# A change to a kernel

A Trainium2 kernel in raw Bass. Each change is traced through the code before it is run; then its result is given, and at the end why.

## The inputs

From the reference program:

~~~python
D_MODEL = 1024
BATCH = 1
SEQ = 1024
DEPTH = 1
CHUNK = 64
Q_BLOCK = 128
MEM_LEN = 256
NORM_EPS = 1e-6
MIX_WIDTH = D_MODEL
MLA_WIDTH = MIX_WIDTH // 2
RWKV_WIDTH = MIX_WIDTH - MLA_WIDTH
MLA_HEADS = 8
MLA_V_DIM = MLA_WIDTH // MLA_HEADS
MLA_NOPE_DIM = MLA_V_DIM
MLA_ROPE_DIM = MLA_NOPE_DIM // 2
MLA_Q_RANK = 3 * D_MODEL // 16
MLA_KV_RANK = D_MODEL // 8
ROPE_THETA = 10000.0
RWKV_HEAD = 64
RWKV_HEADS = RWKV_WIDTH // RWKV_HEAD
DECAY_RANK = 32
ICL_RANK = 32
GATE_RANK = 96
VRES_RANK = 32
GN_EPS = 64e-5
CA_HEADS = 4
CA_HEAD_DIM = D_MODEL // CA_HEADS
D_FF = 4 * D_MODEL
MLA_COLS = MLA_Q_RANK + MLA_KV_RANK + MLA_ROPE_DIM
RWKV_COLS0 = 3 * RWKV_WIDTH + DECAY_RANK + ICL_RANK + GATE_RANK
RWKV_COLS = RWKV_COLS0 + VRES_RANK
IN_COLS0 = MLA_COLS + RWKV_COLS0
IN_COLS = MLA_COLS + RWKV_COLS
kernel_name = "hybrid_mla_rwkv7_stream_encoder"
~~~

The reference program's inputs, by name, type and shape:

~~~text
x: float32 [1, 1024, 1024]
mem: float32 [1, 256, 1024]
positions: int32 [1, 1024]
mix_norm: float32 [1, 1024]
w_in_first: float32 [1024, 2048]
w_in_rest: float32 [0, 1024, 2080]
shift_mu_first: float32 [1696]
shift_mu_rest: float32 [0, 1728]
mla_q_norm: float32 [1, 192]
mla_w_uq: float32 [1, 192, 768]
mla_kv_norm: float32 [1, 128]
mla_w_ukv: float32 [1, 128, 1024]
mla_out_norm: float32 [1, 512]
rwkv_w0: float32 [1, 512]
rwkv_w2: float32 [1, 32, 512]
rwkv_a0: float32 [1, 512]
rwkv_a2: float32 [1, 32, 512]
rwkv_g2: float32 [1, 96, 512]
rwkv_v0: float32 [0, 512]
rwkv_v2: float32 [0, 32, 512]
rwkv_k_k: float32 [1, 512]
rwkv_k_a: float32 [1, 512]
rwkv_r_k: float32 [1, 8, 64]
rwkv_ln_w: float32 [1, 512]
rwkv_ln_b: float32 [1, 512]
w_out: float32 [1, 1024, 1024]
ca_norm: float32 [1, 1024]
mem_norm: float32 [1024]
ca_wq: float32 [1, 1024, 1024]
ca_wkv: float32 [1, 1024, 2048]
ca_wo: float32 [1, 1024, 1024]
mlp_norm: float32 [1, 1024]
mlp_w_up: float32 [1, 1024, 4096]
mlp_w_down: float32 [1, 4096, 1024]
final_norm: float32 [1024]
~~~

## The kernel

This version passes the check below. Parts that the changes do not touch are left out, as marked.

~~~python
from contextlib import ExitStack
import math
import numpy as np
import concourse.bass as bass
from concourse import mybir
F32 = mybir.dt.float32
F32R = mybir.dt.float32r
I32 = mybir.dt.int32
ACT = mybir.ActivationFunctionType
ALU = mybir.AluOpType
AX_X = mybir.AxisListType.X
P = 128
D = 1024
S = 1024
KT = D // P
NW = S // P
HALF = 512
MEM = 256
CH = 64
NC = S // CH
HD = 64
BLK = 16
LEVELS = 2
# ... lines 24 to 27 left out
PAIRS = 4
# ... lines 29 to 37 left out
T_CQ, T_CQWA, T_CKV, T_GK, T_R, T_K, T_V = 0, 1, 2, 3, 4, 8, 12
# ... lines 39 to 42 left out
C_ID, C_MS, C_ML, C_BQ, C_SEL, C_E1, C_E2, C_BO, C_BM, C_RA, C_RB = (
# ... lines 44 to 46 left out
NCON = 1942
SPARE = 1280
# ... lines 49 to 96 left out
SLOTS = 44
# ... lines 98 to 118 left out
        self.sem, self.names, self.n = semaphore, names, len(names)
# ... lines 120 to 124 left out
    def one(self, name):
        assert self.names[self.next % self.n] == name, (self.names[self.next % self.n], name)
        self.next += 1
        return 1
def build(nc, x_t, mem_t, pos, wall, vecs, con_d, headw, wv_d, lora_d, out_t):
    with ExitStack() as ctx:
# ... lines 131 to 143 left out
        proj, hid, sbx, memr = overlay(("proj", [P, 16, S], F32), ("hid", [P, KT, 2, S], F32R),
# ... lines 145 to 148 left out
        con = sb("con", [P, NCON + SPARE])
# ... lines 150 to 162 left out
        PS = ctx.enter_context(nc.psum_tensor("PS", [P, 8, HALF], F32))
        def two(b):
            return PS[:, b:b + 2, :].rearrange("p a n -> p (a n)")
        def win(w):
            return slice(P * w, P * w + P)
# ... lines 168 to 195 left out
        rAL = [hs_[:, t:t + S].rearrange("p (w h n) -> p w h n", w=NW, h=2) for t in (0, 3072)]
        rXX = [hs_[:, t:t + 2048].rearrange("p (a w h n) -> p a w h n", a=2, w=NW, h=2) for t in (1024, 5120)]
        rQ = [sc_w[:, P * n:P * n + P].rearrange("p (h n) -> p h n", h=2) for n in range(2)]
# ... lines 199 to 207 left out
        rST = tmp[:, :, :].rearrange("p a (c h n) -> p (a c) h n", h=2, n=HD)
# ... lines 209 to 215 left out
        def chunk(c):
            return slice(CH * c, CH * c + CH)
# ... lines 218 to 386 left out
        P_POOL = Steps(sem("prep_pool"), each(["rt", "kh", "bh"]))
        O_PE = Steps(sem("post_pe"), each(["vs0", "vs1", "lg0", "lg1"]))
        O_ACT = Steps(sem("post_act"), each(["ysq", "vl0", "vl1", "vf"]))
# ... lines 390 to 404 stand in the diff
                l_pe += [f"mn{v}" for v in ab]
                l_pool += [f"dg{v}" for v in ab]
                l_dve += [f"mt{p}_{g}"]
                for k in range(4):
                    c = 4 * g + k
                    if c < NC - 1:
                        l_dve += [f"st{p}_{c}"]
# ... lines 412 to 418 stand in the diff
                        l_act += [f"y{ab[k // 2]}"]
                    if more and k >= 2:
                        l_act += [f"{x}{nx[k - 2]}" for x in ("ag", "bk", "vz")]
                if more:
                    l_pe += [f"akv{v}" for v in nx]
                    l_act += [f"akv{v}" for v in nx]
        L_PE, L_ACT, L_DVE, L_POOL = (Steps(sem("loop_pe"), l_pe), Steps(sem("loop_act"), l_act),
# ... lines 426 to 431 stand in the diff
                return ()
            if i < 9:
                return ((0,), (1,), (2,), (3, 4), (5, 6), (7, 8, 9), (10, 11), (12, 13, 14), (15, 16, 17))[i]
# ... lines 435 to 448 left out
        STEPS = (MP_ACT, MP_DVE, MP_PE, M_PE, M_ACT, M_DVE, M_POOL, P_PE, P_ACT, P_DVE, P_POOL, O_PE, O_ACT, O_DVE,
                 L_PE, L_ACT, L_DVE, L_POOL, C_PE, C_ACT, C_DVE, W_SUM, X_SUM, EV)
        block = ctx.enter_context(nc.Block())
        @block.sync
        def _(sp):
# ... lines 454 to 462 left out
            sp.dma_start(con[:, 0:NCON], con_d).then_inc(con_loaded, 16)
# ... lines 464 to 482 left out
            sp.dma_start(posi, pos.broadcast_to([P, S])).then_inc(pos_loaded, 16)
# ... lines 484 to 512 left out
            def inverse(n):
# ... lines 514 to 519 left out
                if n >= 2:
                    sp.wait_ge(L_PE.sem, L_PE.at(f"pg{n - 2}_{NW - 1}", -1))
# ... lines 522 to 542 left out
            sp.wait_ge(L_PE.sem, L_PE.at(f"tok2_{NW - 1}", -1))
# ... lines 544 to 548 left out
            def loop_read(name):
                sp.wait_ge(L_PE.sem, L_PE.at(name, -1))
# ... lines 551 to 619 left out
        def _(pool):
# ... lines 621 to 636 left out
            nc.gpsimd.memset(step[:, 0:S:CH], 0.0).then_inc(step_made, 1)
            split_weights(U_IN, 10)
            def pair_norm(p):
# ... lines 640 to 644 left out
                nc.gpsimd.tensor_tensor(mFac, mSq, con[:, C_NH:C_NH + 16], ALU.pow).then_inc(
                    M_POOL.sem, M_POOL.one(f"pw{p}"))
            def prep(n, s):
                i = n % 2
                wt = rW.rearrange("p (c t) -> p c t", c=NC)[:, :, CH - 1:CH].broadcast_to([P, NC, CH])
                if s == 17:
                    pool.wait_ge(P_ACT.sem, P_ACT.at(f"W_{n}", -1))
                    if n >= 2:
                        pool.wait_ge(L_PE.sem, L_PE.at(f"ry{n - 2}_{NW - 1}", -1))
# ... lines 654 to 665 left out
            def value_split(u):
                high, low = v_homes[u]
                pool.wait_ge(mv_loaded[u], 16)
                if u == 0:
                    pool.wait_ge(L_PE.sem, L_PE.at(f"tok2_{NW - 1}", -1))
                if u == 1:
                    pool.wait_ge(xn_ready, KT + 3)
                if u == 2:
                    pool.wait_ge(L_PE.sem, L_PE.at(f"tok3_{NW - 1}", -1))
# ... lines 675 to 684 left out
            for p in range(PAIRS):
# ... lines 686 to 688 left out
                if p == PAIRS - 2:
                    for s in range(SLOTS):
                        prep(0, s)
            for p in range(PAIRS):
                for g in range(NW // 2):
                    for k in range(2):
                        w, i = 2 * g + k, k
                        if w >= 2:
                            pool.wait_ge(L_DVE.sem, L_DVE.at(f"mt{p}_{w // 2 - 1}", -1))
                        elif p >= 1:
                            pool.wait_ge(L_DVE.sem, L_DVE.at(f"mt{p - 1}_{NW // 2 - 1}", -1))
                        if w == 0:
                            pool.wait_ge(P_ACT.sem, P_ACT.at(f"wt1_{p}", -1))
                            pool.wait_ge(rp_dve, RP_SET)
                        nc.gpsimd.tensor_tensor(
                            rDg[0:HD, 256 * i:256 * i + 256].rearrange("p (c h n) -> p c h n", c=2, h=2),
# ... lines 705 to 712 stand in the diff
            pool.wait_ge(L_PE.sem, L_PE.at(f"y{PAIRS - 1}_{NC - 1}", -1))
            split_weights(U_OUT, 10)
            for u in range(K_EARLY, KT):
# ... lines 716 to 725 left out
            for g in range(SLOT_END):
# ... lines 727 to 734 left out
                elif n and part == P1:
# ... lines 736 to 749 left out
        def _(pe):
# ... lines 751 to 849 left out
            def m_at(st, name):
                pe.wait_ge(st.sem, st.at(name, -1))
# ... lines 852 to 953 left out
            def r_at(st, name):
                pe.wait_ge(st.sem, st.at(name, -1))
# ... lines 956 to 959 left out
            def prep(n, s):
                i, wa, sem_ = n % 2, slice(64, P), P_PE.sem
                def one(name):
                    return P_PE.one(f"{name}_{n}")
# ... lines 964 to 1001 left out
                if s == BONUS:
                    r_at(P_DVE, f"rk_{n}")
                    block_sums(0, C_BO, proj[:, T_R + n, :], 7).then_inc(sem_, one("rk0"))
                if s == BONUS + 1:
                    r_at(P_DVE, f"bv0_{n}")
                    block_sums(1, C_BO, proj[:, T_R + n, :], 7).then_inc(sem_, one("rk1"))
            def post(m, s):
                y, sem_ = proj[:, T_R + m, :], O_PE.sem
                def one(name):
                    return O_PE.one(f"{name}_{m}")
# ... lines 1012 to 1019 left out
                if s == 16:
                    r_at(O_ACT, f"vl1_{m}")
                    pe.wait_ge(gate_loaded, 16 * (m + 1))
                    low_rank(lora_g[m % 2][0:96], slice(0, 96), T_GK, 6, 0).then_inc(sem_, one("lg0"))
                if s == 17:
                    if m < PAIRS - 1:
                        r_at(O_DVE, f"out0_{m}")
                    low_rank(lora_g[m % 2][0:96], slice(0, 96), T_GK, 6 if m < PAIRS - 1 else 0, 1).then_inc(sem_, one("lg1"))
            def scores(p, w):
# ... lines 1029 to 1033 left out
                if w % 2:
                    r_at(L_DVE, f"sc{p}_{w - 1}")
                elif w >= 2:
                    r_at(L_DVE, f"mt{p}_{w // 2 - 1}")
                elif p >= 1:
                    r_at(L_DVE, f"mt{p - 1}_{NW // 2 - 1}")
                for h, c in ((0, 0), (1, 1), (0, 1), (1, 0)):
                    rows = slice(HD * h, HD * h + HD)
                    nc.tensor.matmul(PS[chunk(c), h, 0:CH], rB[i][rows, win(w)][:, chunk(c)], rAR[i][rows, w, 1, chunk(c)],
                                     start=True, stop=True)
                    last = nc.tensor.matmul(PS[chunk(c), h, CH:3 * CH].rearrange("p (a n) -> p a n", a=2),
                                            proj[rows, T_K + p, win(w)][:, chunk(c)], rAR[i][rows, w, :, chunk(c)],
                                            start=True, stop=True)
                last.then_inc(L_PE.sem, L_PE.one(f"sc{p}_{w}"))
            def tokens(p, w):
# ... lines 1049 to 1051 left out
                r_at(L_DVE, f"sc{p}_{w + 1 - w % 2}")
                nc.tensor.transpose(PS[:, b, 0:P], rAR[i][:, w, 0, :], ident)
                nc.tensor.transpose(PS[:, b, P:2 * P], rBh[i][:, win(w)], ident)
                nc.tensor.transpose(PS[:, b, 2 * P:3 * P], rKh[i][:, win(w)], ident)
                nc.tensor.matmul(PS[:, b, 3 * P:4 * P], proj[:, T_V + p, win(w)], con[:, C_CV:C_CV + P],
                                 start=True, stop=True).then_inc(
                    L_PE.sem, L_PE.one(f"tok{p}_{w}"))
            def a_v(p, w):
                s = w % 2
                r_at(L_ACT, f"vz{p}_{w}")
                for h in range(2):
                    for c in range(2):
                        last = nc.tensor.matmul(PS[chunk(c), s, HD * h:HD * h + HD], rSC[s][chunk(c), h, 1, :],
                                                rVZ[s][chunk(c), h, HD:P], start=True, stop=True)
                last.then_inc(L_PE.sem, L_PE.one(f"akv{p}_{w}"))
            def double_q(lv, p, w):
# ... lines 1068 to 1106 stand in the diff
                                                rAG[s][chunk(c), h, :], start=True, stop=True)
                last.then_inc(L_PE.sem, L_PE.one(f"pg{p}_{w}"))
# ... lines 1109 to 1114 stand in the diff
                    def to_y(c):
                        return PS[HD:P, 2 + 2 * s + c, CH * h:CH * h + CH]
                    def from_b(c, to, cols):
                        nc.tensor.matmul(to, rPG[s][chunk(c), h, cols], rSC[s][chunk(c), h, 0, :], start=True, stop=False)
                    def from_k(c):
                        nc.tensor.matmul(to_y(c), rVZ[s][chunk(c), h, HD:P], rSC[s][chunk(c), h, 2, :], start=False, stop=True)
                    from_b(0, to_r(0), slice(0, HD))
                    from_b(1, to_y(1), slice(HD, P))
                    from_b(1, to_r(1), slice(0, HD))
                    from_b(0, to_y(0), slice(HD, P))
                    from_k(0)
                    from_k(1)
                    for c in range(2):
                        last = nc.tensor.matmul(to_r(c), con[:, C_SEL + CH * h:C_SEL + CH * h + CH],
                                                rAR[p % 2][:, w, 1, chunk(c)], start=False, stop=True)
                last.then_inc(L_PE.sem, L_PE.one(f"ry{p}_{w}"))
            def carry(p, w):
                s = w % 2
                for h in range(2):
                    hc = slice(HD * h, HD * h + HD)
                    to = slice(P * s + HD * h, P * s + HD * h + HD)
                    def take(c, cols, left, k, start, stop):
                        return nc.tensor.matmul(PS[cols, c, to], left[chunk(c), h, cols], rBK[s][chunk(c), k, hc],
                                                start=start, stop=stop)
                    low, high = slice(0, HD), slice(HD, P)
# ... lines 1140 to 1145 left out
                last.then_inc(L_PE.sem, L_PE.one(f"mn{p}_{w}"))
            def state(p, c):
                s = c // 2 % 2
                r_at(L_DVE, f"mt{p}_{c // 4}")
                r_at(L_ACT, f"ry{p}_{c // 2}")
                if c >= 1:
                    r_at(L_DVE, f"st{p}_{c - 1}")
                mt = rMT[:, 256 * s:256 * s + 256].rearrange("p (c h n) -> p c h n", c=2, h=2)
                for h in range(2):
                    last = nc.tensor.matmul(PS[0:HD, 2 + 2 * s, HD * h:HD * h + HD], mt[:, c % 2, h, :],
                                            rST[:, c, h, :], start=True, stop=True)
                last.then_inc(L_PE.sem, L_PE.one(f"st{p}_{c}"))
            def outputs(p, c):
                w = c // 2
                s = w % 2
                r_at(L_ACT, f"ry{p}_{w}")
                if c >= 1:
                    r_at(L_DVE, f"st{p}_{c - 1}")
                cc = slice(CH * (c % 2), CH * (c % 2) + CH)
                for h in range(2):
                    last = nc.tensor.matmul(PS[HD * h:HD * h + HD, 3 + 2 * s, cc], rST[:, c, h, :],
# ... lines 1167 to 1172 stand in the diff
                    attention_end(s)
                if p < PAIRS - 1:
                    prep(p + 1, s)
                elif s == 9:
                    memory_sums()
            def memory_sums():
                r_at(P_DVE, f"bv1_{PAIRS - 1}")
                for kt in range(KT):
                    pe.wait_ge(mm_act, kt // 4 + 1)
                    last = nc.tensor.matmul(PS[:, 7, 0:MEM], con[:, C_ONE:C_ONE + 1].broadcast_to([P, P]),
# ... lines 1183 to 1185 left out
            def memory_values(u):
                high, low = v_homes[u % 3]
                if u < V_EARLY:
                    pe.wait_ge(mv_first_rest, u + 1)
                else:
                    pe.wait_ge(mv_rest, u - V_EARLY + 1)
                pe.wait_ge(mn_rest, u // 2 + 1)
                if u == 0:
                    pe.wait_ge(mm_act, 3)
                    r_at(L_ACT, f"y{PAIRS - 1}_{NW - 2}")
                    r_at(L_DVE, f"st{PAIRS - 1}_{NC - 2}")
                for t in range(2):
                    for a, w in ((0, high), (0, low), (1, high)):
                        for half in range(2):
                            last = nc.tensor.matmul(PS[:, V_BANKS[t][half], :], memn(u, a)[:, win(t)], w[:, halves(half)],
                                                    start=(u == 0 and a == 0 and w is high), stop=(u == KT - 1 and a == 1))
                last.then_inc(mv_done, 1)
            def memory_keys(u):
# ... lines 1204 to 1210 left out
                for kt in range(KT):
                    for w, b in ((high, 0), (high, 1), (low, 0)):
                        last = nc.tensor.matmul(PS[:, 6 + u % 2, 0:MEM], w[:, win(kt)], memn(kt, b),
# ... lines 1214 to 1254 left out
                    if stage is scores and w or stage is tokens and not w:
                        keep_busy(2 + w, 2 * P)
                    stage(0, w)
# ... lines 1258 to 1274 stand in the diff
                        beside(p, t + 4 + k)
                    for k in range(4):
                        c = 4 * g + k
                        if k == 0:
                            outputs(p, c)
                        if c < NC - 1:
# ... lines 1281 to 1289 stand in the diff
            for u, s in enumerate((6, 7, 16, 17)):
                memory_values(u)
                post(PAIRS - 1, s)
# ... lines 1293 to 1308 left out
            def c_at(st, name):
                pe.wait_ge(st.sem, st.at(name, -1))
            def cscores(g):
# ... lines 1312 to 1316 left out
                for w in range(2):
                    for k in range(2):
                        last = nc.tensor.matmul(PS[:, 4 + g % 2, MEM * w:MEM * w + MEM], cQ[:, 2 * a + k, win(2 * j + w)],
# ... lines 1320 to 1418 left out
        def _(act):
# ... lines 1420 to 1424 left out
            def heads(n):
                for kt in range(KT):
                    act.wait_ge(scaled, KT * n + kt + 1)
                    nc.scalar.copy(xn[:, kt, 0, :], tmp[:, kt % 2, :]).then_inc(head_ready, 1)
# ... lines 1429 to 1446 left out
            nc.scalar.activation(mCos, mT[1], ACT.Sin, bias=con[:, C_PI2:C_PI2 + 1], scale=-1.0).then_inc(
                MP_ACT.sem, MP_ACT.one("cos"))
            act.wait_ge(acc_free, T_CQ + 3)
            nc.scalar.activation(mQ, proj[:, T_CQ, :], ACT.Square).then_inc(MP_ACT.sem, MP_ACT.one("sq1"))
            act.wait_ge(acc_free, T_CQWA + 3)
            nc.scalar.activation(mK[0:HD], proj[0:HD, T_CQWA, :], ACT.Square).then_inc(MP_ACT.sem, MP_ACT.one("sq2"))
            act.wait_ge(acc_free, T_CKV + 3)
            nc.scalar.activation(mP[0], proj[:, T_CKV, :], ACT.Square).then_inc(MP_ACT.sem, MP_ACT.one("sq3"))
            def latent_factor(bank, name, rows, dst):
                act.wait_ge(MP_PE.sem, MP_PE.at(f"s{name}", -1))
                nc.scalar.activation(dst, two(bank), ACT.Ln, bias=con[:, C_EPS:C_EPS + 1], scale=1.0 / rows).then_inc(
# ... lines 1458 to 1463 left out
            nc.scalar.activation(proj[64:96, T_CQWA, :], proj[64:96, T_CQWA, :], ACT.Tanh).then_inc(rp_act, 1)
            act.wait_ge(acc_free, T_GK + 3)
            nc.scalar.activation(proj[0:96, T_GK, :], proj[0:96, T_GK, :], ACT.Tanh, scale=0.5).then_inc(rp_act, 1)
            act.wait_ge(MP_DVE.sem, MP_DVE.at("kr", -1))
            act.wait_ge(MP_DVE.sem, MP_DVE.at("cq1", -1))
            nc.scalar.copy(cq_upper, proj[0:HD, T_CQWA, HALF:S]).then_inc(MP_ACT.sem, MP_ACT.one("cqu"))
            def m_at(st, name):
                act.wait_ge(st.sem, st.at(name, -1))
            def keys(h):
                m_at(M_PE, f"kp{h}")
                nc.scalar.copy(mK[0:HD, 0:HALF], PS[0:HD, 2, :])
                nc.scalar.copy(mK[0:HD, HALF:S], PS[HD:P, 3, :]).then_inc(M_ACT.sem, M_ACT.one(f"k{h}"))
            def values(p):
                m_at(M_PE, f"vp{p}")
                nc.scalar.copy(mV.rearrange("p w n -> p (w n)"), two(4)).then_inc(M_ACT.sem, M_ACT.one(f"v{p}"))
# ... lines 1479 to 1488 left out
            def turned(h, q):
# ... lines 1490 to 1494 left out
                nc.scalar.copy(mPT[q % 2][:, 0:P * (q + 1)], two(4)[:, 0:P * (q + 1)]).then_inc(
                    M_ACT.sem, M_ACT.one(f"t{h}_{q}"))
            def keep_other(h, j):
# ... lines 1498 to 1502 left out
                nc.scalar.copy(mO[h // 2 % 2][own, n * j:n * j + n], PS[other, 6, 0:n]).then_inc(
# ... lines 1504 to 1507 left out
            def r_at(st, name):
                act.wait_ge(st.sem, st.at(name, -1))
            def prep(n, s):
                i, sem_ = n % 2, P_ACT.sem
                def one(name):
                    return P_ACT.one(f"{name}_{n}")
# ... lines 1514 to 1523 left out
                if s == 5:
                    r_at(P_DVE, f"kk_{n}")
                    if n >= 2:
                        r_at(L_PE, f"tok{n - 2}_{NW - 1}")
                    nc.scalar.activation(rBh[i], rKK, ACT.Square).then_inc(sem_, one("kksq"))
                if s in (6, 7):
                    r_at(P_PE, f"ks{s - 6}_{n}")
                    if s == 6 and n >= 2:
                        r_at(L_PE, f"tok{n - 2}_{NW - 1}")
# ... lines 1533 to 1544 left out
                if s == 12:
                    if n >= 2:
                        r_at(L_POOL, f"dg{n - 2}_{NW - 1}")
                    wt = rW.rearrange("p (c t) -> p c t", c=NC)[:, :, CH - 1]
                    nc.scalar.copy(rWT[i][:, :, 0], wt[0:HD]).then_inc(sem_, one("wt0"))
                    nc.scalar.copy(rWT[i][:, :, 1], wt[HD:P]).then_inc(sem_, one("wt1"))
                if s == 17:
                    r_at(P_DVE, f"nkk_{n}")
                    if n >= 2:
                        r_at(L_PE, f"tok{n - 2}_{NW - 1}")
                    nc.scalar.copy(rAR[i][:, :, 0, :].rearrange("p w (c t) -> p w c t", c=2)[:, :, :, 0],
                                   rKK.rearrange("p (w c t) -> p w c t", w=NW, c=2)[:, :, :, 0]).then_inc(
                        sem_, one("afirst"))
            def post(m, s):
                if s == 2:
                    r_at(L_ACT, f"y{m}_{NW - 1}")
                    if m >= 1:
                        r_at(O_DVE, f"out1_{m - 1}")
                    nc.scalar.activation(rSq, proj[:, T_R + m, :], ACT.Square).then_inc(O_ACT.sem, O_ACT.one(f"ysq_{m}"))
                if s in (6, 7):
                    r_at(O_PE, f"vs{s - 6}_{m}")
                    nc.scalar.activation(rSq[:, halves(s - 6)], PS[:, 6, :], ACT.Ln, bias=con[:, C_GE:C_GE + 1]).then_inc(
# ... lines 1567 to 1570 left out
            def tokens(p, w):
                s = w % 2
                tok = PS[:, s, :].rearrange("p (k h n) -> p k h n", k=4, h=2)
                r_at(L_PE, f"tok{p}_{w}")
                nc.scalar.copy(rAG[s][:, :, 0:HD], tok[:, 0]).then_inc(L_ACT.sem, L_ACT.one(f"ag{p}_{w}"))
                nc.scalar.copy(rBK[s].rearrange("p k (h n) -> p k h n", h=2), tok[:, 1:3]).then_inc(
                    L_ACT.sem, L_ACT.one(f"bk{p}_{w}"))
                nc.scalar.copy(rVZ[s][:, :, HD:P], tok[:, 3]).then_inc(L_ACT.sem, L_ACT.one(f"vz{p}_{w}"))
            def a_v(p, w):
                s = w % 2
                r_at(L_PE, f"akv{p}_{w}")
# ... lines 1582 to 1587 stand in the diff
                    prep(p + 1, s)
                else:
                    memory_step(s)
            def mixed_high(i):
# ... lines 1592 to 1602 left out
                nc.scalar.copy(xn[:, at, 0, :], mixed(kt)).then_inc(head_ready, 1)
            def memory_high(k):
                act.wait_ge(mm_dve, 2 * k + 2)
                r_at(O_DVE, f"yb_{1 if k < 3 else 2}")
                nc.scalar.copy(mem_tiles[k][:, :, 0, :], mem_raw[k // 2][:, HALF * (k % 2):HALF * (k % 2) + HALF].rearrange(
                    "p (k t) -> p k t", k=2)).then_inc(mn_head, 1)
            def memory_step(s):
# ... lines 1610 to 1614 left out
                if s == 10:
                    act.wait_ge(mm_pe, 1)
                    nc.scalar.activation(mem_rs, PS[:, 7, 0:MEM], ACT.Ln, bias=con[:, C_EPS:C_EPS + 1],
# ... lines 1618 to 1632 left out
            def value_high(u):
                act.wait_ge(mv_loaded[u], 16)
                act.wait_ge(mv_done, u - 2)
                nc.scalar.copy(v_homes[u % 3][0], v_raw[u]).then_inc(mv_head, 1)
            def value_out(k):
                t, half = k // 2, k % 2
                act.wait_ge(mv_done, KT)
                nc.scalar.copy(cV[:, t, halves(half)], PS[:, V_BANKS[t][half], :]).then_inc(mv_out, 1)
            def key_high(u):
# ... lines 1642 to 1644 left out
                nc.scalar.copy(k_homes[u][0], k_raw[u % 3]).then_inc(mk_head, 1)
            def key_out(u):
                act.wait_ge(mk_done, u + 1)
                nc.scalar.copy(cK[:, u, :], PS[:, 6 + u % 2, 0:MEM]).then_inc(mk_out, 1)
# ... lines 1649 to 1667 left out
                if h % 2 == 1 and h < MLA_HEADS - 1:
                    values(h // 2 + 1)
            for w in range(2):
# ... lines 1671 to 1682 stand in the diff
                            L_ACT.sem, L_ACT.one(f"pg{p}_{w}"))
                    beside(p, t + 4)
                    for w in ab:
                        r_at(L_PE, f"ry{p}_{w}")
                        nc.scalar.copy(rRY[w % 2].rearrange("p c h n -> p c (h n)"), PS[:, 2 + 2 * (w % 2):4 + 2 * (w % 2), 0:P]).then_inc(
                            L_ACT.sem, L_ACT.one(f"ry{p}_{w}"))
# ... lines 1689 to 1702 stand in the diff
            post(PAIRS - 1, 2)
            mixed_high(6)
            value_high(3)
# ... lines 1706 to 1726 left out
            for kt in range(KT):
                act.wait_ge(scaled, KT + kt + 1)
                nc.scalar.copy(xn[:, kt, 0, :], tmp[:, kt % 2, :]).then_inc(head_ready, 1)
                if 1 <= kt <= 4:
                    key_out(kt + 3)
            with act.Fori(0, 4) as i:
                for k in range(2):
                    act.wait_ge(acc_ready, 2 * i + (U_Q + k + 3))
                    nc.scalar.copy(cQ[:, bass.ds(2 * i + k, 1), :].rearrange("p a t -> p (a t)"),
# ... lines 1736 to 1754 left out
            def w_high(g):
# ... lines 1756 to 1774 left out
                nc.scalar.copy(w_split_of(g)[:, 0, :], w_source(g)).then_inc(mw_head, 1)
            def x_high(d):
# ... lines 1777 to 1788 left out
                nc.scalar.copy(x_split_of(d)[:, 0, :], x_source(d)).then_inc(mx_head, 1)
            def x_stage(d):
                act.wait_ge(mx_rest, d - 1) if d >= 2 else None
                nc.scalar.copy(PS[:, PS_BANKS + d % 2, :], x_source(d)).then_inc(mx_staged, 1)
            def keep(g):
                n, part, j = part_of(g)
                if part == P1:
# ... lines 1796 to 1804 left out
                    nc.scalar.copy(home, PS[:, g % PS_BANKS, :]).then_inc(part_kept, 1)
# ... lines 1806 to 1855 left out
        def _(dve):
# ... lines 1857 to 1897 left out
            nc.vector.tensor_copy(mask_row[:, 0:P], con[0:1, C_RA:C_RA + P]).then_inc(mask_made, 1)
            nc.vector.tensor_copy(mask_row[:, P:2 * P], con[0:1, C_RB:C_RB + P]).then_inc(mask_made, 1)
            def evict(u, first, n, src, ready, count, freed, parts):
# ... lines 1901 to 1907 left out
                nc.vector.scalar_tensor_tensor(proj[:, t, first + 1:first + 1 + m], src[:, 0:m], vec[:, V_MU + t:V_MU + t + 1],
                                               proj[:, t, first + 1:first + 1 + m], ALU.mult, ALU.add).then_inc(freed, 1)
# ... lines 1910 to 1962 left out
            nc.vector.tensor_scalar(proj[0:96, T_GK, :], proj[0:96, T_GK, :], 0.5, 0.5, ALU.mult, ALU.add).then_inc(
# ... lines 1964 to 1968 left out
            def m_at(st, name):
                dve.wait_ge(st.sem, st.at(name, -1))
# ... lines 1971 to 2002 left out
            def r_at(st, name):
                dve.wait_ge(st.sem, st.at(name, -1))
            def halves(k):
                return slice(HALF * k, HALF * k + HALF)
            def prep(n, s):
# ... lines 2008 to 2080 left out
                if s in SUBST:
                    for j in SUBST[s]:
# ... lines 2083 to 2089 left out
                        r(nc.vector.tensor_tensor(part, bA[:, j + 1:BLK, j:j + 1].broadcast_to(shape),
                                                  bX[:, j:j + 1, 0:j + 1].broadcast_to(shape), ALU.mult), f"xm{j}")
# ... lines 2092 to 2096 left out
            def post(m, s):
                y = proj[:, T_R + m, :]
# ... lines 2099 to 2116 left out
            def masked_scores(p, w):
                s = w % 2
                r_at(L_PE, f"sc{p}_{w}")
                nc.vector.tensor_tensor(rSC[s].rearrange("p h k n -> p h (k n)"), PS[:, 0:2, 0:3 * CH],
# ... lines 2121 to 2126 stand in the diff
                    attention_end(s)
                if p < PAIRS - 1:
                    prep(p + 1, s)
                else:
                    memory_step(s)
# ... lines 2132 to 2207 left out
            nc.vector.tensor_copy(rST[HD:P], ident[HD:P, HD:P].rearrange("p (a b n) -> p a b n", a=1, b=1)
                                  .broadcast_to([HD, NC, 2, HD])).then_inc(rp_dve, 1)
            nc.vector.memset(rST[0:HD, 0], 0.0).then_inc(rp_dve, 1)
# ... lines 2211 to 2237 stand in the diff
                    r_at(L_PE, f"mn{p}_{ab[1]}")
                    nc.vector.tensor_tensor(
                        rMT.rearrange("p (s c n) -> p c s n", s=2, c=2),
                        PS[:, 0:2, 0:256].rearrange("p c (s n) -> p c s n", s=2),
                        rDg.rearrange("p (s c n) -> p c s n", s=2, c=2), ALU.add).then_inc(
                        L_DVE.sem, L_DVE.one(f"mt{p}_{g}"))
                    beside(p, t + 6)
                    for k in range(4):
                        c = 4 * g + k
                        if c < NC - 1:
                            r_at(L_PE, f"st{p}_{c}")
# ... lines 2249 to 2257 stand in the diff
            post(PAIRS - 1, 15)
            value_low(5)
            post(PAIRS - 1, 16)
# ... lines 2261 to 2283 left out
            def crow_max(g):
                cols = slice(2 * (g % 8), 2 * (g % 8) + 2)
# ... lines 2286 to 2526 left out
        for st in STEPS:
# ... lines 2528 to 2596 left out
~~~

## The check

Each version is built for the chip and then run in the instruction-level simulator with its race detector on. The run must end, and the outputs must be finite and agree with the reference within bounds. A version can fail by a data race, a semaphore race, a deadlock, NaN or inf, wrong values, a read of memory that it has not written, or a refusal by the build. The simulator fills memory that was never written with NaN and refuses most reads of bytes that still belong to an earlier tile.

## Change 1, to the kernel above

~~~diff
--- before.py
+++ after.py
@@ -390,15 +390,15 @@
         O_DVE = Steps(sem("post_dve"), each(["yn", "yb", "out0", "out1"]))
         l_pe, l_act, l_dve, l_pool = ["sc0_0", "sc0_1", "tok0_0", "tok0_1", "akv0_0", "akv0_1"], [], ["sc0_0", "sc0_1"], []
         l_act += [f"{x}0_{w}" for w in range(2) for x in ("ag", "bk", "vz")] + [f"akv0_{w}" for w in range(2)]
+        for lv in range(LEVELS):
+            for x in ("q", "z"):
+                l_pe += [f"{x}{lv}_0_{w}" for w in range(2)]
+                l_dve += [f"{x}{lv}_0_{w}" for w in range(2)]
         for p in range(PAIRS):
             for g in range(NW // 2):
                 ab = [f"{p}_{2 * g + k}" for k in range(2)]
                 more = g < NW // 2 - 1 or p < PAIRS - 1
                 nx = [f"{p}_{2 * g + 2 + k}" if g < NW // 2 - 1 else f"{p + 1}_{k}" for k in range(2)]
-                for lv in range(LEVELS):
-                    for x in ("q", "z"):
-                        l_pe += [f"{x}{lv}_{v}" for v in ab]
-                        l_dve += [f"{x}{lv}_{v}" for v in ab]
                 for x in ("pg", "ry"):
                     l_pe += [f"{x}{v}" for v in ab]
                     l_act += [f"{x}{v}" for v in ab]
@@ -412,7 +412,9 @@
                     l_pe += ([f"y{p}_{c}", f"st{p}_{c}"] if k == 0 else
                              [f"st{p}_{c}", f"y{p}_{c}"] if c < NC - 1 else [f"y{p}_{c}"])
                     if more:
-                        l_pe += [f"sc{nx[k]}" if k < 2 else f"tok{nx[k - 2]}"]
+                        doubling = [f"{'qz'[k % 2]}{k // 2}_{v}" for v in nx]
+                        l_pe += doubling + [f"sc{nx[k]}" if k < 2 else f"tok{nx[k - 2]}"]
+                        l_dve += doubling
                     if more and k < 2:
                         l_dve += [f"sc{nx[k]}"]
                     if k % 2:
@@ -426,6 +428,10 @@
                                       Steps(sem("loop_dve"), l_dve), Steps(sem("loop_pool"), l_pool))
         def following(p, g, k):
             return (p, 2 * g + 2 + k) if g < NW // 2 - 1 else (p + 1, k)
+        def places(g, k):
+            return range(11 * g + 7 + 2 * k, 11 * g + 9 + 2 * k)
+        def place_of(p, s):
+            return (p, s) if s < SLOTS else (p + 1, s - SLOTS)
         def beside_heads(h, q):
             i = 9 * (h - BESIDE) + q
             if h < BESIDE:
@@ -705,8 +711,8 @@
                             ident[0:HD, 0:HD].rearrange("p (a b n) -> p a b n", a=1, b=1).broadcast_to([HD, 2, 2, HD]),
                             rWT[p % 2][:, 2 * w:2 * w + 2].rearrange("p c (h n) -> p c h n", n=1).broadcast_to(
                                 [HD, 2, 2, HD]), ALU.mult).then_inc(L_POOL.sem, L_POOL.one(f"dg{p}_{w}"))
-                    for s in range(11 * g, 11 * g + 11):
-                        if p < PAIRS - 1:
+                    for s in range(11 * g + 4 * (g > 0), 11 * g + 15):
+                        if p < PAIRS - 1 and s < SLOTS:
                             prep(p + 1, s)
                     if p == PAIRS - 1 and g >= 1:
                         value_split(g - 1)
@@ -1068,39 +1074,34 @@
                 s = w % 2
                 if lv == 0:
                     pe.wait_ge(xx_loaded[w // 4], 64 * (p + 1))
-                    if w >= 2:
-                        r_at(L_DVE, f"st{p}_{2 * (w - 2) + 1}")
-                    elif p >= 1:
-                        r_at(L_DVE, f"st{p - 1}_{NC - 3 + w}")
                 else:
                     r_at(L_DVE, f"z{lv - 1}_{p}_{w}")
                 for h in range(2):
                     for c in range(2):
-                        last = nc.tensor.matmul(PS[chunk(c), 2 + 2 * s, CH * h:CH * h + CH], rAL[p % 2][chunk(c), w, h, :],
+                        last = nc.tensor.matmul(PS[chunk(c), 2 + 2 * s, 2 * P + CH * h:2 * P + CH * h + CH], rAL[p % 2][chunk(c), w, h, :],
                                                 rXX[p % 2][chunk(c), 1, w, h, :], start=True, stop=True)
                 last.then_inc(L_PE.sem, L_PE.one(f"q{lv}_{p}_{w}"))
             def double_z(lv, p, w):
                 s = w % 2
                 r_at(L_DVE, f"q{lv}_{p}_{w}")
-                if lv == 0:
-                    if w >= 2:
-                        r_at(L_ACT, f"y{p}_{w - 2}")
-                    elif p >= 1:
-                        r_at(L_ACT, f"y{p - 1}_{NW - 2 + w}")
                 if lv < LEVELS - 1:
                     for h in range(2):
                         for c in range(2):
-                            nc.tensor.matmul(PS[chunk(c), 3 + 2 * s, CH * h:CH * h + CH], rQ[s][chunk(c), h, :],
+                            nc.tensor.matmul(PS[chunk(c), 3 + 2 * s, 2 * P + CH * h:2 * P + CH * h + CH], rQ[s][chunk(c), h, :],
                                              rXX[p % 2][chunk(c), 0, w, h, :], start=True, stop=True)
                 for h in range(2):
                     for c in range(2):
-                        last = nc.tensor.matmul(PS[chunk(c), 3 + 2 * s, P + CH * h:P + CH * h + CH],
+                        last = nc.tensor.matmul(PS[chunk(c), 3 + 2 * s, 3 * P + CH * h:3 * P + CH * h + CH],
                                                 rXX[p % 2][chunk(c), 0, w, h, :], rQ[s][chunk(c), h, :], start=True, stop=True)
                 last.then_inc(L_PE.sem, L_PE.one(f"z{lv}_{p}_{w}"))
             def solve(p, w):
                 s = w % 2
                 r_at(L_ACT, f"akv{p}_{w}")
                 r_at(L_DVE, f"z{LEVELS - 1}_{p}_{w}")
+                if w >= 2:
+                    r_at(L_DVE, f"st{p}_{2 * (w - 2) + 1}")
+                elif p >= 1:
+                    r_at(L_DVE, f"st{p - 1}_{NC - 3 + w}")
                 for h in range(2):
                     for c in range(2):
                         last = nc.tensor.matmul(PS[chunk(c), 2 + 2 * s, win(h)], rXX[p % 2][chunk(c), 1, w, h, :],
@@ -1109,6 +1110,10 @@
             def local(p, w):
                 s = w % 2
                 r_at(L_ACT, f"pg{p}_{w}")
+                if w >= 2:
+                    r_at(L_ACT, f"y{p}_{w - 2}")
+                elif p >= 1:
+                    r_at(L_ACT, f"y{p - 1}_{NW - 2 + w}")
                 for h in range(2):
                     def to_r(c):
                         return PS[0:HD, 2 + 2 * s + c, CH * h:CH * h + CH]
@@ -1167,6 +1172,9 @@
                                             rRY[s][:, c % 2, h, :], start=True, stop=True)
                 last.then_inc(L_PE.sem, L_PE.one(f"y{p}_{c}"))
             def beside(p, s):
+                p, s = place_of(p, s)
+                if p == PAIRS:
+                    return
                 if p >= 1:
                     post(p - 1, s - POST)
                 else:
@@ -1258,17 +1266,17 @@
             pe.wait_ge(rp_dve, RP_SET)
             for bank in (2, 4, 3):
                 keep_busy(bank, HALF)
+            for lv in range(LEVELS):
+                for w in range(2):
+                    double_q(lv, 0, w)
+                beside(0, 2 * lv)
+                for w in range(2):
+                    double_z(lv, 0, w)
+                beside(0, 2 * lv + 1)
             for p in range(PAIRS):
                 for g in range(NW // 2):
                     ab, t = (2 * g, 2 * g + 1), 11 * g
                     more = g < NW // 2 - 1 or p < PAIRS - 1
-                    for lv in range(LEVELS):
-                        for w in ab:
-                            double_q(lv, p, w)
-                        beside(p, t + 2 * lv)
-                        for w in ab:
-                            double_z(lv, p, w)
-                        beside(p, t + 2 * lv + 1)
                     for k, stage in enumerate((solve, local, carry)):
                         for w in ab:
                             stage(p, w)
@@ -1281,9 +1289,14 @@
                             state(p, c)
                         if k > 0:
                             outputs(p, c)
+                        first, second = places(g, k)
+                        if more:
+                            for n in range(2):
+                                (double_z if k % 2 else double_q)(k // 2, *following(p, g, n))
+                        beside(p, first)
                         if more:
                             (scores if k < 2 else tokens)(*following(p, g, k % 2))
-                        beside(p, t + 7 + k)
+                        beside(p, second)
                     if more:
                         for k in range(2):
                             a_v(*following(p, g, k))
@@ -1582,6 +1595,9 @@
                 nc.scalar.copy(rAG[s][:, :, HD:P], PS[:, s, 0:P].rearrange("p (h n) -> p h n", h=2)).then_inc(
                     L_ACT.sem, L_ACT.one(f"akv{p}_{w}"))
             def beside(p, s):
+                p, s = place_of(p, s)
+                if p == PAIRS:
+                    return
                 if p >= 1:
                     post(p - 1, s - POST)
                 if p < PAIRS - 1:
@@ -1671,12 +1687,12 @@
                 tokens(0, w)
             for w in range(2):
                 a_v(0, w)
+            for s in range(4):
+                beside(0, s)
             for p in range(PAIRS):
                 for g in range(NW // 2):
                     ab, t = (2 * g, 2 * g + 1), 11 * g
                     more = g < NW // 2 - 1 or p < PAIRS - 1
-                    for s in range(t, t + 4):
-                        beside(p, s)
                     for w in ab:
                         r_at(L_PE, f"pg{p}_{w}")
                         nc.scalar.copy(rPG[w % 2].rearrange("p h n -> p (h n)"), PS[:, 2 + 2 * (w % 2), 0:256]).then_inc(
@@ -1689,14 +1705,16 @@
                     beside(p, t + 5)
                     beside(p, t + 6)
                     for k in range(4):
+                        first, second = places(g, k)
                         if k % 2:
                             w = ab[k // 2]
                             r_at(L_PE, f"y{p}_{2 * w + 1}")
                             nc.scalar.copy(proj[:, T_R + p, win(w)], PS[:, 3 + 2 * (w % 2), 0:P]).then_inc(
                                 L_ACT.sem, L_ACT.one(f"y{p}_{w}"))
+                        beside(p, first)
                         if more and k >= 2:
                             tokens(*following(p, g, k - 2))
-                        beside(p, t + 7 + k)
+                        beside(p, second)
                     if more:
                         for k in range(2):
                             a_v(*following(p, g, k))
@@ -2121,6 +2139,9 @@
                                         con[:, C_MS:C_MS + 3 * CH].rearrange("p (a n) -> p a n", a=1).broadcast_to(
                                             [P, 2, 3 * CH]), ALU.mult).then_inc(L_DVE.sem, L_DVE.one(f"sc{p}_{w}"))
             def beside(p, s):
+                p, s = place_of(p, s)
+                if p == PAIRS:
+                    return
                 if p >= 1:
                     post(p - 1, s - POST)
                 else:
@@ -2211,27 +2232,31 @@
             for s in range(2):
                 nc.vector.memset(rVZ[s][:, :, 0:HD], 0.0).then_inc(rp_dve, 1)
             nc.vector.memset(ssum[HD:P, 0:512], 0.0).then_inc(rp_dve, 1)
+            def masked_q(lv, p, w):
+                s = w % 2
+                r_at(L_PE, f"q{lv}_{p}_{w}")
+                mask = con[:, C_BQ + CH * lv:C_BQ + CH * lv + CH].rearrange("p (a n) -> p a n", a=1)
+                nc.vector.tensor_tensor(rQ[s], PS[:, 2 + 2 * s, 2 * P:3 * P].rearrange("p (h n) -> p h n", h=2),
+                                        mask.broadcast_to([P, 2, CH]), ALU.mult).then_inc(
+                    L_DVE.sem, L_DVE.one(f"q{lv}_{p}_{w}"))
+            def added_z(lv, p, w):
+                s = w % 2
+                r_at(L_PE, f"z{lv}_{p}_{w}")
+                a0 = 0 if lv < LEVELS - 1 else 1
+                xx = rXX[p % 2][:, a0:2, w].rearrange("p a h n -> p a (h n)")
+                nc.vector.tensor_tensor(xx, PS[:, 3 + 2 * s, P * (2 + a0):4 * P].rearrange("p (a n) -> p a n", n=P),
+                                        xx, ALU.add).then_inc(L_DVE.sem, L_DVE.one(f"z{lv}_{p}_{w}"))
+            for lv in range(LEVELS):
+                for w in range(2):
+                    masked_q(lv, 0, w)
+                beside(0, 2 * lv)
+                for w in range(2):
+                    added_z(lv, 0, w)
+                beside(0, 2 * lv + 1)
             for p in range(PAIRS):
                 for g in range(NW // 2):
                     ab, t = (2 * g, 2 * g + 1), 11 * g
                     more = g < NW // 2 - 1 or p < PAIRS - 1
-                    for lv in range(LEVELS):
-                        for w in ab:
-                            s = w % 2
-                            r_at(L_PE, f"q{lv}_{p}_{w}")
-                            mask = con[:, C_BQ + CH * lv:C_BQ + CH * lv + CH].rearrange("p (a n) -> p a n", a=1)
-                            nc.vector.tensor_tensor(rQ[s], PS[:, 2 + 2 * s, 0:P].rearrange("p (h n) -> p h n", h=2),
-                                                    mask.broadcast_to([P, 2, CH]), ALU.mult).then_inc(
-                                L_DVE.sem, L_DVE.one(f"q{lv}_{p}_{w}"))
-                        beside(p, t + 2 * lv)
-                        for w in ab:
-                            s = w % 2
-                            r_at(L_PE, f"z{lv}_{p}_{w}")
-                            a0 = 0 if lv < LEVELS - 1 else 1
-                            xx = rXX[p % 2][:, a0:2, w].rearrange("p a h n -> p a (h n)")
-                            nc.vector.tensor_tensor(xx, PS[:, 3 + 2 * s, P * a0:2 * P].rearrange("p (a n) -> p a n", n=P),
-                                                    xx, ALU.add).then_inc(L_DVE.sem, L_DVE.one(f"z{lv}_{p}_{w}"))
-                        beside(p, t + 2 * lv + 1)
                     for s in (t + 4, t + 5):
                         beside(p, s)
                     r_at(L_POOL, f"dg{p}_{ab[1]}")
@@ -2249,9 +2274,14 @@
                             nc.vector.tensor_copy(rST[0:HD, c + 1].rearrange("p h n -> p (h n)"),
                                                   PS[0:HD, 2 + 2 * (c // 2 % 2), 0:P]).then_inc(
                                 L_DVE.sem, L_DVE.one(f"st{p}_{c}"))
+                        first, second = places(g, k)
+                        if more:
+                            for n in range(2):
+                                (added_z if k % 2 else masked_q)(k // 2, *following(p, g, n))
+                        beside(p, first)
                         if more and k < 2:
                             masked_scores(*following(p, g, k))
-                        beside(p, t + 7 + k)
+                        beside(p, second)
             mixed_low(6)
             value_low(3)
             value_low(4)
~~~

### Trace

1. The hunks in order.
- 390: the `q`/`z` names of group (0,0) move before the loops in `l_pe` and `l_dve`.
- 412: `doubling` names of the next group go into the k loop of both lists.
- 426: new `places(g, k)` and `place_of`.
- 705: the Pool `prep` slots shift by 4 per group.
- 1068: `double_q` moves to columns 256:384 of bank 2+2s and loses its `st` waits. `double_z` moves to columns 256:512 of bank 3+2s and loses its `y` waits. `solve` gains the `st` waits.
- 1109: `local` gains the `y` waits.
- 1167, 1582, 2121: `beside` wraps slots through `place_of`.
- 1258, 1671, 2211: prologues; `masked_q` and `added_z` read the new columns.
- 1281, 2249: the k loops take the doubling and two `beside` slots; 1689: the ACT k loop takes two `beside` slots only.

2. Name order. PE issues state/outputs, then two doubling names, then `sc` or `tok`; `l_pe` has `doubling + [sc or tok]` after `y`/`st`. DVE issues `st`, two doubling names, `sc`; `l_dve` matches. k=0,1,2,3 gives q0, z0, q1, z1 in the list and in `(double_z if k % 2 else double_q)(k // 2, ...)`. The assert in `one` holds.

3. Slots. Group g runs 11g+4..6, then `places` gives 11g+7..11g+14; group g+1 starts at 11g+15. For g=3 the last are 44..47, mapped to (p+1, 0..3), and dropped when p+1 = 4. The prologue covers (0, 0..3). Pool runs 0..14, 15..25, 26..36, 37..43. Each slot runs once and in rising order.

4. Shapes. `2*P + CH*h` spans 256:384 and `3*P + CH*h` spans 384:512, inside the 512 fp32 of a bank. `added_z` reads 256:512 for a0=0 and 384:512 for a0=1, both written by `double_z` at that level. The operands are legal, with one PSUM input per DVE op.

5. The rule for banks. The Trainium skill, page "PSUM — Partial Sum Buffer", states that two engines on one bank and 32-partition quadrant at once collide, even at disjoint columns, and that guards must go by bank. The new columns therefore separate the data but not the accesses. All doubling writes cover partitions 0:128, as `chunk(c)` takes c = 0, 1.

6. Banks of the k loop. `state(p, c)` writes `PS[0:HD, 2 + 2*s, 0:128]` with s = c//2 % 2: bank 2 for k=0,1 and bank 4 for k=2,3. DVE copies it from `PS[0:HD, 2 + 2 * (c // 2 % 2), 0:P]`. `outputs` writes bank 3 for k=0,1 and bank 5 for k=2,3; ACT copies bank 3 at k=1 and bank 5 at k=3.

7. First trip, p=0, g=0, k=0. PE issues `outputs(0,0)`, `state(0,0)` (bank 2, increments `st0_0`), then `double_q(0, 0, 2)`: w=2, s=0, bank 2. At lv=0 its only remaining wait is `pe.wait_ge(xx_loaded[0], 64)`, the same value that the prologue's `double_q(0, 0, 0)` already passed. DVE waits `r_at(L_PE, "st0_0")` and reads bank 2, partitions 0:64. Does any wait put the matmuls after that read? The DVE increment `st0_0` is first awaited on PE by `state(0,1)` at k=1, after the doubling. Does any wait put the read after the matmuls? The read waits only on PE `st0_0`, which precedes `q0_0_2` in `l_pe`. So the PE write `PS[chunk(0), 2, 256:320]` and the DVE read of bank 2 share quadrants 0 and 1 with no order, and both are released by the end of the same matmul. Lines 1281 to 1289 are printed in the diff and hold no wait between `state` and the doubling. This is a bank conflict.

8. The removed waits. In the old code `double_q` at lv=0, w=2 waited DVE `st0_1`, which closed exactly this pair by bank. That wait now sits in `solve`, which is issued a group later, and it does not cover the doubling.

9. k=1, same group. `state(0,1)` waits DVE `st0_0` and writes bank 2. DVE's `masked_q(0,0,2)` reads bank 2 at 256:384 after `st0_0` in its queue, so the awaited value does not cover it; the write is released as that read may start, a second conflict. Then `outputs(0,1)` increments `y0_1`, and ACT copies `PS[:, 3, 0:P]`. `double_z(0, 0, 2)` writes bank 3 after only `r_at(L_DVE, "q0_0_2")`; the ACT wait `y0_0` went to `local`. PE write against ACT read on bank 3 is unordered, and so is DVE's `added_z` read against that ACT read.

10. k=2 and k=3. `state(0,2)` writes bank 4 after DVE `st0_1`. `double_q(1, 0, 3)` writes bank 4 after DVE `z0_0_3`, which precedes `st0_2` in `l_dve`, so it is unordered with the DVE copy of state 2. At k=3 `double_z(1, 0, 3)` writes bank 5 after DVE `q1_0_3` while ACT copies `y0_1` from bank 5. The pattern repeats on a middle trip, p=1, g=2, where c=8 gives bank 2 and w=6 gives bank 2. At p=3, g=3 `more` is false and no doubling runs.

11. SBUF buffers. `rQ[s]` is rewritten by `masked_q(1)` after PE `q1`, whose matmuls follow the `z0` matmuls that read it; "TensorE: Matmul & The Clock Gate" states that matmuls complete in program order, so this closes. `added_z` writes `rXX[p % 2][:, a0:2, w]` after PE `z`, by the same order. `solve` still waits `z1` before reading `rXX`.

12. Accumulation bits. Doubling matmuls use `start=True`, which clears the bank's bits. The groups of `local` and `carry` open and close between PE stages, and `state` and `outputs` are single matmuls, so no doubling matmul falls inside an open group.

13. Deadlock. At g=3, k=0 PE waits `xx_loaded[0] >= 64*(p+2)` after slot 39, where the old order had it after slot 43. That load follows the `SUBST` steps of `prep(p+1)`; the slot numbers and the `inverse` waits are left out, so this is not settled. It would first arise at p=0, g=3. The printed doubling waits form no cycle: DVE `q0` needs PE `q0`, PE `z0` needs DVE `q0`, each earlier in its producer's list.

14. Weighing. The build should pass, as names, shapes and slots agree. The first fault met is that of step 7, at p=0, g=0, k=0: the matmuls of `double_q(0, 0, 2)` into bank 2 have no order with DVE's copy of state 0 from the same bank and quadrants, on every schedule. Steps 9 and 10 add more of the kind, and the possible hang of step 13 lies three groups later. The bytes are disjoint, so values could be right if only addresses were compared, but the check counts a bank conflict as a data race. The forecast is a data race on PSUM bank 2.

Verdict before the run: it fails with a data race (chance of passing: 12 in 100).

### Result

The version failed with a data race.

~~~text
PsumBankConflict: PSUM bank conflict (core 0): DVE READ(PS) and the earlier PE WRITE(PS) both use PSUM bank 2, partitions 0-31, and nothing orders them: the earlier instruction is PE instruction #1917 and engine DVE is only synchronized with PE instructions through #1914.
Prior Instruction I-4014 :  PE Matmult out=[dt.float32@PS_set+1344:[[4096, 64], [1, 64]]] in=[dt.float32@H_set+2368:[[8192, 64], [1, 64]], dt.float32@H_set+320:[[8192, 64], [1, 64]]] start_tensor_calc=True stop_tensor_calc=True tile_size=(64, 64) tile_position=(0, 0) 
Current Instruction I-15803 : DVE TensorCopy wait:S[loop_pe]>=22 out=[dt.float32@tmp_set+128:[[2048, 64], [1, 128]]] in=[dt.float32@PS_set+1024:[[4096, 64], [1, 128]]]  update:S[loop_dve]++1
~~~

## Trying a fix

Step 7 found it: #1917 is `double_q(0, 0, 2)` at h=1, c=0, offset 1344 in bank 2; the copy waits `loop_pe` 22, `st0_0`, #1914. PE needs waits before doubling and before the next state and outputs (steps 9, 10), plus odd `ry` for bank 4.

~~~diff
--- before.py
+++ after.py
@@ -1284,4 +1284,7 @@
                     for k in range(4):
                         c = 4 * g + k
+                        if more and k > 0:
+                            np_, nw_ = following(p, g, 1)
+                            r_at(L_DVE, f"{'qz'[(k - 1) % 2]}{(k - 1) // 2}_{np_}_{nw_}")
                         if k == 0:
                             outputs(p, c)
@@ -1292,4 +1295,10 @@
                         first, second = places(g, k)
                         if more:
+                            if k % 2:
+                                r_at(L_ACT, f"y{p}_{ab[k // 2]}")
+                            else:
+                                r_at(L_DVE, f"st{p}_{c}")
+                            if k == 0:
+                                r_at(L_ACT, f"ry{p}_{ab[1]}")
                             for n in range(2):
                                 (double_z if k % 2 else double_q)(k // 2, *following(p, g, n))
~~~

Each doubling now follows the `st`, `y` or `ry` reads of its banks, and each later `state` or `outputs` follows the DVE reads of the doubling before it. Every awaited step precedes its consumer's need for later PE work, so the printed waits form no cycle, and no count changes. What remains is step 13: `xx_loaded` is awaited after slot 39, which rests on left-out slot numbers. Wrapped slots 44 to 47 could also hide a fault. Chance of passing: 76 in 100.

The patched version passed the check.

The run confirms that the added waits close the conflict and that the wait on `xx_loaded` does not hang; nothing was run on a chip. The patch cures the fault and keeps the new columns and the early doubling. It gives up the overlap of each doubling with the pending `st`, `y` and odd `ry` copies. At k=1 `state` needs only the even window's `q0`, so awaiting the odd one is slightly more order. No wait was tested alone.

## Why change 1 failed

The rule comes from the Trainium skill, "PSUM — Partial Sum Buffer": two engines on one bank and quadrant at the same time collide, even at disjoint columns. In the original kernel the doubling ran at the head of the next group, behind `r_at(L_DVE, f"st{p}_{2 * (w - 2) + 1}")` and the `y` waits; the change moved those waits to `solve` and `local`. A chip would be harmed where the two overlap: error 1004 and wrong data for the reader.

The trace in hindsight. Step 7 decided it: it named the bank, the trip and the pair, on the rule of step 5. The message names the h=1 matmul at columns 320:384, where step 7 quoted the h=0 one of the same call. The conflicts of steps 9 and 10 were not reached in the failing run; the patched version orders those pairs as well. It also orders pairs that the trace did not list, among them `double_q` into bank 4 at k=0 against the ACT copy of the odd `ry`, `outputs` into bank 5 at k=2 against the DVE read of `z0`, and `state` into bank 4 at k=3 against the DVE read of the odd window's `q1`. Step 13 was left open. The patched version ran to the end with that `xx_loaded` wait and the slot order unchanged and with waits only added, so the feared hang does not arise. Step 12 leaned on the partly unprinted `carry`.

To carry over. When a PE stage is moved between another matmul and its evacuation, list the banks and quadrants of both and find a wait that orders the new write against the pending read. Do the same for the new stage's own reads and the next matmul into that bank. Moving the output to other columns of the same bank does not replace a removed wait.
